# A change to a kernel

A Trainium2 kernel in raw Bass. Each change is traced through the code before it is run; then its result is given, and at the end why.

## The inputs

From the reference program:

~~~python
D_MODEL = 1024
BATCH = 1
SEQ = 512
DEPTH = 2
DEC_BATCH = 8
DEC_SEQ = 1
PAST_LEN = 4096
PAGE_SIZE = 128
ML_HEADS = 4
ML_DH = 128
ML_W = ML_HEADS * ML_DH
GLA_HEADS = 4
GLA_DK = 64
GLA_DV = 128
GLA_KW = GLA_HEADS * GLA_DK
GLA_VW = GLA_HEADS * GLA_DV
GLA_RANK = 16
GLA_TAU = 16.0
POOL_GROUPS = 4
POOL_GDIM = 128
POOL_W = POOL_GROUPS * POOL_GDIM
POOL_WINDOWS = (2, 4, 8, 16)
POOL_BUF = 15
N_BRANCH = 3
CHUNK = 64
D_FF = 2816
N_EXPERTS = 8
TOP_K = 2
D_FF_EXPERT = 1408
N_DENSE = (DEPTH + 1) // 2
N_MOE = DEPTH // 2
EPS = 1e-6
NEG = -1e30
IN_SPLITS = (ML_W, ML_W, ML_W, ML_HEADS, ML_HEADS, ML_W,
             GLA_KW, GLA_KW, GLA_VW, GLA_RANK, GLA_VW,
             POOL_W, N_BRANCH * D_MODEL)
D_IN = sum(IN_SPLITS)
kernel_name = 'hybrid_mlstm_gla_pool_decoder_step'
~~~

The reference program's inputs, by name, type and shape:

~~~text
x_prompt: float32 [1, 512, 1024]
x_sample: float32 [8, 1, 1024]
state_mlstm_C: float32 [2, 8, 4, 128, 128]
state_mlstm_n: float32 [2, 8, 4, 128]
state_mlstm_m: float32 [2, 8, 4]
state_gla_S: float32 [2, 8, 4, 64, 128]
state_pool_buf: float32 [2, 8, 15, 512]
norm1_g: float32 [2, 1024]
w_in: float32 [2, 1024, 7192]
mlstm_if_bias: float32 [2, 2, 4]
mlstm_norm_g: float32 [2, 512]
gla_gate_w: float32 [2, 16, 256]
gla_gate_b: float32 [2, 256]
gla_norm_g: float32 [2, 512]
pool_w: float32 [2, 4, 128, 128]
pool_scale: float32 [2, 512]
w_branch: float32 [2, 3, 512, 1024]
w_out: float32 [2, 1024, 1024]
norm2_g: float32 [2, 1024]
ffn_wg: float32 [1, 1024, 2816]
ffn_wu: float32 [1, 1024, 2816]
ffn_wd: float32 [1, 2816, 1024]
router_w: float32 [1, 1024, 8]
moe_wg: float32 [1, 8, 1024, 1408]
moe_wu: float32 [1, 8, 1024, 1408]
moe_wd: float32 [1, 8, 1408, 1024]
final_norm_g: float32 [1024]
~~~

## The kernel

This version passes the check below. Parts that the changes do not touch are left out, as marked.

~~~python
from contextlib import ExitStack
import numpy as np
import concourse.bass as bass
from concourse import mybir
F32 = mybir.dt.float32
F32R = mybir.dt.float32r
ALU = mybir.AluOpType
ACT = mybir.ActivationFunctionType
AX = mybir.AxisListType
P = 128
DEPTH = 2
D = 1024
KT = D // P
NP_TOK, NS_TOK = 512, 8
T = NP_TOK + NS_TOK
HALF = T // 2
TT = NP_TOK // P
H = 4
DK = 64
WINDOWS = (2, 4, 8, 16)
POOL_BUF = 15
F_TILES = 2816 // P
E = 8
NJ = 16
FE_TILES = 1408 // P
CAP = 168
WIDE = 192
REST = CAP - P
EPS = 1e-6
MASKED = -1e30
Z_SMALL, Z_GK, Z_GQ, Z_GV, Z_Q, Z_K, Z_V, Z_PU, Z_MO = 0, 1, 3, 5, 9, 13, 17, 21, 25
N_GATES = 2 * H + 3 * KT
S_BRANCH = Z_MO + N_GATES
S_OUT = S_BRANCH + KT // 2 * 3
S_MIX = S_OUT + KT
S_DOWN = 2 * F_TILES
S_FFN = S_DOWN + F_TILES
S_JOB = 3 * FE_TILES
LAYER1 = S_MIX + S_FFN
ROUTER = LAYER1 + S_MIX
MOE0 = ROUTER + 1
N_SLABS = MOE0 + E * S_JOB
O_BRANCH = Z_MO + N_GATES
O_OUT = O_BRANCH + KT // 2 * 6
O_MIX = O_OUT + KT
O_DOWN = 2 * F_TILES
O_FFN = O_DOWN + KT
O_LAYER1 = O_MIX + O_FFN
O_ROUTER = O_LAYER1 + O_MIX
RAW = 4
SPL = 3
FF_TILES = 6
FF_TURN = 2 * FF_TILES
FF_TURNS, FF_REST = divmod(F_TILES, FF_TILES)
GATE_PLACES = 6
C_ID, C_ONE, C_NEG, C_KEEP, C_SEL, C_INV, C_IOTA = 0, 128, 256, 384, 512, 1024, 1088
C_PART = C_IOTA + WIDE
C_TIE, C_EPS, C_HM = C_PART + 2 * NJ, C_PART + 2 * NJ + 64, C_PART + 2 * NJ + 65
N_CONST = C_HM + 2
V_N1, V_N2, V_ML, V_GLA, V_GB, V_PS, V_FN, N_VEC = 0, 8, 16, 20, 24, 26, 30, 38
class Steps:
    def __init__(self, sem, **phases):
        self.sem, self.end, n = sem, {}, 0
        for name, k in phases.items():
            n += k
            self.end[name] = n
        self.total = n
    def after(self, name, rep=0):
        return rep * self.total + self.end[name]
JOB_PLACE = [i % RAW for i in range(6 * RAW)] + [i % (RAW - 1) for i in range(S_JOB - 6 * RAW)]
def place(n):
    return n % RAW if n < MOE0 else (MOE0 + JOB_PLACE[(n - MOE0) % S_JOB]) % RAW
def arrivals(n, j=0):
    before = sum(place(m) == place(n) for m in range(n + 1))
    a_turn = range(MOE0, MOE0 + S_JOB) if n >= MOE0 else range(FF_TURN)
    return 16 * before + j * (16 * sum(place(m) == place(n) for m in a_turn))
def turn(n):
    return S_JOB if n >= MOE0 else FF_TURN
def down_slab(f):
    return 3 * f + 4 if f < FE_TILES - 1 else S_JOB - 1
REST_ON_GPSIMD = [2, 3] + [down_slab(f) for f in range(FE_TILES)]
def rest_on_gpsimd(n):
    return n >= MOE0 and (n - MOE0) % S_JOB in REST_ON_GPSIMD
def rests(n, j=0):
    own = rest_on_gpsimd(n)
    return (sum(rest_on_gpsimd(m) == own for m in range(n + 1)) +
            j * (sum(rest_on_gpsimd(m) == own for m in range(MOE0, MOE0 + S_JOB))
                 if n >= MOE0 else FF_TURN))
def slab_before(n):
    return max(m for m in range(n) if place(m) == place(n))
def token_tile(tt):
    return slice(tt * P, (tt + 1) * P)
def branch_out(k):
    return O_BRANCH + k - 2 * H
def decoder(nc, slabs, x_in, vectors, if_bias, gate_w, pool_w, consts, ml_m0, ml_n0, ml_C0,
# ... lines 96 to 98 left out
    def sb(name, shape, dt=F32, where=ctx):
        return where.enter_context(nc.sbuf_tensor(name, shape, dt))
    def sem(name):
        return ctx.enter_context(nc.semaphore(name))
    ps = ctx.enter_context(nc.psum_tensor("ps", [P, 8, 512], F32))
# ... lines 104 to 107 left out
    w_hi = sb("w_hi", [P, SPL, KT, P], F32R)
# ... lines 109 to 159 left out
    S = sb("S", [P, 2, P], where=gla_a)
# ... lines 161 to 228 left out
    J = sb("J", [E, NJ], where=moe)
# ... lines 230 to 236 left out
    G = sb("G", [P, 5, WIDE], F32R, where=moe)
    GT = sb("GT", [P, 2, T], F32R, where=moe)
    hg = sb("hg", [P, KT, 2 * CAP], F32R, where=moe)
# ... lines 240 to 298 left out
    g_ready, gathered, weighed, cw_ready = (sem(n) for n in ("g_ready", "gathered", "weighed", "cw_ready"))
    hg_hi_ready, hg_lo_ready = sem("hg_hi_ready"), sem("hg_lo_ready")
    job_cols, placed, gt_ready = sem("job_cols"), sem("placed"), sem("gt_ready")
    m_sum, m_sig, m_gate, m_up, m_act = (sem(n) for n in ("m_sum", "m_sig", "m_gate", "m_up", "m_act"))
# ... lines 303 to 309 left out
    def evac(o, j=0):
        return emptied[o % 2], j * FF_TILES + (o // 2 + 1)
    def hidden(buf, j, t):
        return buf[:, bass.ds(j * FF_TILES + t, 1)].rearrange("p o t -> p (o t)")
    def gate_slab(f):
        return 3 * f - 1 if f else 0
    def gate_back(l, k):
        at = N_GATES * l + k
        return at % GATE_PLACES, (gate_in[at % GATE_PLACES], 16 * (at // GATE_PLACES + 1))
    def gate_kept(l, k):
        return gate_stored[k % 2], 16 * (N_GATES // 2 * l + k // 2 + 1)
    def split_whole(n, j=0):
        return (lo_ready_gpsimd if rest_on_gpsimd(n) else lo_ready), rests(n, j)
    def out_ps(o):
        return ps[:, 2 * (o % 2):2 * (o % 2) + 2, 0:HALF]
    def gathered_ps(b):
        return ps[:, 2 * b:2 * b + 2, 0:2 * WIDE].rearrange("p b (a c) -> p b a c", a=2)[:, :, :, 0:CAP]
    def hg_part(b, lo):
        return hg[:, 4 * b:4 * b + 4, CAP * lo:CAP * (lo + 1)].rearrange("p (b a) c -> p b a c", a=2)
    def y_ps(ct):
        return ps[0:(P, REST)[ct], 4 + 2 * ct:6 + 2 * ct]
    def halves(ap):
        return ap.rearrange("p (a b) -> p a b", a=2)
    def mixers_done(l):
        return ((po.sem, po.after("y3", l)), (st_S, 16 * (l + 1)), (st_Ss, 32 * (l + 1)),
                (st_C, 16 * H * (l + 1)), (st_nm, 48 * (l + 1)), (st_Cs, 16 * H * (l + 1)),
                (st_ns, 16 * (l + 1)))
# ... lines 337 to 344 left out
        def load(n, j):
            sp.wait_ge(*split_whole(slab_before(n), j))
            sp.dma_start(raw[:, place(n)], slabs[bass.ds(j * FF_TURN + n, 1)].rearrange(
                "o p k c -> p (o k) c")).then_inc(arrived[place(n)], 16)
# ... lines 349 to 380 left out
    def _(pool):
        steps = [0]
        def step(ins):
            ins.then_inc(po.sem, 1)
            steps[0] += 1
            pool.wait_ge(po.sem, steps[0])
        def pool_average(l, gi):
# ... lines 388 to 394 left out
            if gi > 0:
                pool.wait_ge(po.sem, po.after(f"mm{gi - 1}", l))
            step(nc.gpsimd.tensor_scalar(pd[:, 0:NP_TOK], src, 1.0 / w, None, ALU.mult))
            step(tt_op(pd[:, 0:16], src[:, 0:16], inv_count[:, gi], ALU.mult))
# ... lines 399 to 408 left out
        for l in range(DEPTH):
# ... lines 410 to 462 left out
            def branch_rest(t, nth):
                pool.wait_ge(br_hi_ready, 12 * l + nth)
                nc.gpsimd.tensor_tensor(br_lo[:, t], br[:, t], br_hi[:, t].bitcast(F32),
                                        ALU.subtract).then_inc(br_lo_gpsimd, 1)
            for k in range(N_GATES):
                if k == GATE_PLACES:
# ... lines 469 to 481 left out
        def rest(n, j=0):
            pool.wait_ge(hi_ready, j * S_JOB + (n + 1))
            nc.gpsimd.tensor_tensor(w_lo[:, n % SPL], raw[:, place(n)], w_hi[:, n % SPL].bitcast(F32),
                                    ALU.subtract).then_inc(lo_ready_gpsimd, 1)
        pool.wait_ge(h_lo_ready, 8 * 6)
        for buf in (yt_hi, yt_lo):
# ... lines 488 to 497 left out
    def _(act):
        def split_hi(n, j=0):
            act.wait_ge(arrived[place(n)], arrivals(n, j))
            if n >= SPL:
                act.wait_ge(slab_done, j * turn(n) + (n - SPL + 1))
            nc.scalar.activation(w_hi[:, n % SPL], raw[:, place(n)], ACT.Copy).then_inc(hi_ready, 1)
        def out_done(n):
            act.wait_ge(slab_done, n + 1)
        def norm(r, hs, ready):
            if r > 0:
                act.wait_ge(h_lo_ready, 8 * hs)
            for kk in range(KT):
                i = 8 * r + kk
                for s, n in ready(kk):
                    act.wait_ge(s, n)
                if i >= 2:
                    act.wait_ge(squares_used, i - 1)
                nc.scalar.activation(sq[:, kk % 2], x[:, kk], ACT.Square).then_inc(squared, 1)
            if r == 0:
                split_hi(0)
                split_hi(1)
            act.wait_ge(squares_used, 8 * (r + 1))
            if r > 0:
                act.wait_ge(normed, 8 * r)
            nc.scalar.activation(halves(rs[:, 0]), ps[:, 4:6, 0:HALF], ACT.Ln, bias=eps,
                                 scale=1.0 / D).then_inc(rs_steps, 1)
            act.wait_ge(rs_steps, 2 * r + 1)
            nc.scalar.activation(rs[:, 0], rs[:, 0], ACT.Exp, scale=-0.5).then_inc(rs_steps, 1)
            if r < 4:
                for kk in range(KT):
                    act.wait_ge(normed, 8 * r + kk + 1)
                    nc.scalar.activation(h_hi[:, kk], sq[:, kk % 2], ACT.Copy).then_inc(h_hi_ready, 1)
        def inputs(l, nb, ob):
            for i in range(Z_MO):
                n, o = nb + i, ob + i
                split_hi(n + 2)
                if i == Z_SMALL:
# ... lines 535 to 538 left out
                    nc.scalar.activation(halves(row_f[:]), src[32:32 + H], ACT.Identity,
                                         bias=ifb[:, l, 1:2]).then_inc(rows.sem, 1)
                    nc.scalar.activation(halves(glr[:]), src[64:80], ACT.Copy).then_inc(emptied[o % 2], 1)
                    continue
                for first, buf, at in ((Z_GV, gv, 0), (Z_Q, q, 0), (Z_V, v, 0), (Z_PU, br, 8)):
                    if first <= i < first + 4:
                        out_done(n)
                        nc.scalar.activation(halves(buf[:, at + i - first]), out_ps(o),
                                             ACT.Copy).then_inc(emptied[o % 2], 1)
        def gla(l):
            act.wait_ge(g.sem, g.after("loga_pe", l))
# ... lines 550 to 571 left out
            for tt in range(TT):
                act.wait_ge(g.sem, g.after("turn", l))
                nc.scalar.activation(gvt[:, tt], ps[:, 4 + tt], ACT.Copy).then_inc(g.sem, 1)
            fill(1)
            for tt in range(TT):
                act.wait_ge(g.sem, g.after("turnk", l))
                nc.scalar.activation(gkt[:, tt], ps[:, 4 + tt, 0:256], ACT.Copy).then_inc(g.sem, 1)
            fill(1)
            for tt in range(TT):
# ... lines 581 to 583 left out
                nc.scalar.activation(br[:, 4:8, token_tile(tt)],
                                     ps[:, 6, :].rearrange("p (h t) -> p h t", t=P),
                                     ACT.Copy).then_inc(gc.sem, 1)
                fill(1)
            for j in range(2):
                fill(4)
        def mlstm(l):
# ... lines 591 to 601 left out
            for h in range(H):
# ... lines 603 to 605 left out
                nc.scalar.activation(kt[:], ps[:, 4].rearrange("p (a d) -> p a d", d=P),
                                     ACT.Copy).then_inc(ml.sem, 1)
                fill(2)
                at("dm")
# ... lines 610 to 617 left out
                at("out")
                nc.scalar.activation(C_t[:, h], ps[:, 5, 0:P], ACT.Copy).then_inc(ml.sem, 1)
                nc.scalar.activation(n_row[:, h * P:(h + 1) * P], ps[0:1, 5, P:2 * P],
                                     ACT.Copy).then_inc(ml.sem, 1)
                at("cst")
                nc.scalar.activation(den[:], ps[:, 7], ACT.Abs).then_inc(ml.sem, 1)
# ... lines 624 to 628 left out
        def pool_out(l, gi):
            act.wait_ge(po.sem, po.after(f"mm{gi}", l))
            act.wait_ge(st_pu, 16 * (l + 1))
            nc.scalar.activation(halves(br[:, 8 + gi]), ps[:, 4:6, 0:HALF], ACT.Copy,
                                 scale=vec[:, l, V_PS + gi:V_PS + gi + 1]).then_inc(po.sem, 1)
# ... lines 634 to 654 left out
        def fill(k):
            for _ in range(k):
                i, half = divmod(fills[0], 2)
                fills[0] += 1
                if half or i >= N_GATES:
                    continue
                split_hi(fills[1] * LAYER1 + Z_MO + i + 2)
                if i > 0:
                    gate_out(fills[1], i - 1)
        def gate_out(l, i):
            n, o = l * LAYER1 + Z_MO + i, l * O_LAYER1 + Z_MO + i
            out_done(n)
            if i >= 2:
                act.wait_ge(*gate_kept(l, i - 2))
            to = emptied[o % 2] if not H <= i < 2 * H else gate_sig
            nc.scalar.activation(halves(sq[:, i % 2]), out_ps(o), ACT.Sigmoid).then_inc(to, 1)
        def filled(l):
            fill(2 * N_GATES - fills[0])
            gate_out(l, N_GATES - 1)
            for i in range(2):
                act.wait_ge(*gate_kept(l, N_GATES - 2 + i))
        def gates(l):
            for j in (8, 9, 10, 11, 0, 1, 2, 3, 4, 5, 6, 7):
                if j < 8:
                    act.wait_ge(gated, 8 * l + j + 1)
                nc.scalar.activation(br_hi[:, j], br[:, j], ACT.Copy).then_inc(br_hi_ready, 1)
        def merge(l, nb, ob):
            for s in range(KT // 2 * 3):
                split_hi(nb + S_BRANCH + s + 2)
            act.wait_ge(slab_done, nb + S_BRANCH)
            act.wait_ge(mix_steps, 16 * (l + 1))
            for kk in range(KT):
                nc.scalar.activation(h_hi[:, kk], mixed[:, kk], ACT.Copy).then_inc(h_hi_ready, 1)
            for m in range(KT):
                split_hi(nb + S_OUT + m + 2)
        def hidden_tiles(nf, of, j, tiles):
            for t in range(tiles):
                split_hi(nf + 2 * t + 2, j)
                act.wait_ge(slab_done, j * FF_TURN + (nf + 2 * t + 1))
                nc.scalar.activation(halves(sig[:]), out_ps(of + 2 * t), ACT.Sigmoid).then_inc(sig_ready, 1)
                split_hi(nf + 2 * t + 3, j)
                act.wait_ge(*evac(of + 2 * t + 1, j))
                nc.scalar.activation(hidden(a_hi, j, t), af[:, t % 2], ACT.Copy).then_inc(act_hi, 1)
        def feed_forward(nf, of):
            with act.Fori(0, FF_TURNS) as j:
                hidden_tiles(nf, of, j, FF_TILES)
            hidden_tiles(nf, of, FF_TURNS, FF_REST)
            for s in range(F_TILES):
                split_hi(nf + S_DOWN + s + 2)
        def gathered_hi(p):
            act.wait_ge(gathered, p + 1)
            for b in range(2):
                nc.scalar.activation(hg_part(b, 0), gathered_ps(b), ACT.Copy).then_inc(hg_hi_ready, 1)
        def turned(i):
            rws = P if i < 4 else NS_TOK
            for a, (to, ready) in enumerate(((ht_hi, ht_hi_ready), (ht_lo, ht_lo_ready))):
                act.wait_ge(ht_turned, 2 * i + a + 1)
                nc.scalar.activation(to[0:rws, i].rearrange("p (a d) -> p a d", a=2),
                                     ps[0:rws, 2 * a:2 * a + 2], ACT.Copy).then_inc(ready, 1)
        def routing():
            split_hi(ROUTER + 2)
            for i in range(2):
                turned(i)
            act.wait_ge(rt.sem, rt.after("sub"))
            nc.scalar.activation(comb[:], comb[:], ACT.Exp).then_inc(rt.sem, 1)
            for i in range(2, 5):
                turned(i)
        def expert_pass(j):
            s0, f0 = MOE0, j * FE_TILES
            nc.scalar.activation(msig[0:1, 0:1], eps[0:1], ACT.Sigmoid).then_inc(table_loaded, 1)
            for f in range(FE_TILES):
                if f > 0:
                    split_hi(s0 + gate_slab(f) + 2, j)
                act.wait_ge(m_sum, f0 + (f + 1))
                if f == 0:
                    act.wait_ge(table_loaded, j + 1)
                nc.scalar.activation(msig[:], gsum[:], ACT.Sigmoid).then_inc(m_sig, 1)
                split_hi(s0 + gate_slab(f) + 3, j)
                if f > 0:
                    split_hi(s0 + down_slab(f - 1) + 2, j)
                act.wait_ge(m_act, f0 + (f + 1))
                nc.scalar.activation(ma_hi[:, f % 2], ma[:, f % 2], ACT.Copy).then_inc(m_hi, 1)
            split_hi(s0 + down_slab(FE_TILES - 1) + 2, j)
            gathered_hi(j + 1)
            split_hi(s0 + 2, j + 1)
            act.wait_ge(slab_done, j * S_JOB + (s0 + S_JOB))
            act.wait_ge(cw_ready, j * 2 + 2)
            for ct in range(2):
                rws = slice(0, (P, REST)[ct])
                nc.scalar.activation(yt_hi[rws, ct].rearrange("p (a d) -> p a d", a=2), y_ps(ct),
                                     ACT.Copy, scale=cw[rws, ct:ct + 1]).then_inc(yt_hi_ready, 1)
        fills = [0, 0]
        act.wait_ge(loaded, 48)
        for l in range(DEPTH):
            nb, ob = l * LAYER1, l * O_LAYER1
            norm(2 * l, 3 * l, lambda kk: [evac(O_LAYER1 - KT + kk) if l else (x_in_half[kk // 4], 16)])
            inputs(l, nb, ob)
            fills[:] = 0, l
            gla(l)
            mlstm(l)
            filled(l)
            head_norm(l)
            gates(l)
            merge(l, nb, ob)
            norm(2 * l + 1, 3 * l + 2, lambda kk: [evac(ob + O_OUT + kk)])
            if l == 0:
                feed_forward(S_MIX, O_MIX)
            else:
                routing()
                act.wait_ge(rt.sem, rt.after("tables"))
                passes_act = act.value_load(jt[:, NJ:NJ + 1], min_val=E, max_val=NJ - 2)
                split_hi(MOE0 + 2)
                gathered_hi(0)
                with act.Fori(0, passes_act) as j:
                    expert_pass(j)
        norm(4, 6, lambda kk: [] if kk else [(x_added, passes_act * KT + KT)])
    @block.vector
    def _(dve):
        tt_op = nc.vector.tensor_tensor
        ts_op = nc.vector.tensor_scalar
        stt_op = nc.vector.scalar_tensor_tensor
        def split_lo(n, j=0):
            if rest_on_gpsimd(n):
                return
            dve.wait_ge(hi_ready, j * turn(n) + (n + 1))
            tt_op(w_lo[:, n % SPL], raw[:, place(n)], w_hi[:, n % SPL].bitcast(F32),
                  ALU.subtract).then_inc(lo_ready, 1)
        def out_done(n):
            dve.wait_ge(slab_done, n + 1)
        def norm(r, hs):
            gain = vec[:, 1, V_FN:V_FN + KT] if r == 4 else vec[:, r // 2, (V_N1, V_N2)[r % 2]:][:, 0:KT]
            dve.wait_ge(rs_steps, 2 * r + 2)
            for kk in range(KT + 1):
                if kk < KT:
                    if r < 4 and kk >= 2:
                        dve.wait_ge(h_lo_ready, 8 * hs + kk - 1)
                    to = yfin[:, kk] if r == 4 else sq[:, kk % 2]
                    stt_op(to, x[:, kk], gain[:, kk:kk + 1], rs[:, 0], ALU.mult,
                           ALU.mult).then_inc(normed, 1)
                if r < 4 and kk > 0:
                    dve.wait_ge(h_hi_ready, 8 * hs + kk)
                    tt_op(h_lo[:, kk - 1], sq[:, (kk - 1) % 2], h_hi[:, kk - 1].bitcast(F32),
                          ALU.subtract).then_inc(h_lo_ready, 1)
        def inputs(l, nb, ob):
            for i in range(Z_MO):
                n, o = nb + i, ob + i
                split_lo(n + 2)
                for first, last, buf, scale in ((Z_GK, Z_GQ, gk, 1.0), (Z_GQ, Z_GV, gq, DK ** -0.5),
                                                (Z_K, Z_V, k, P ** -0.5)):
                    if first <= i < last:
                        out_done(n)
                        ts_op(halves(buf[:, i - first]), out_ps(o), scale, None,
                              ALU.mult).then_inc(emptied[o % 2], 1)
# ... lines 808 to 885 left out
        def spread(inc, to, rows8):
            inc(tt_op(to, rows8.unsqueeze(1).to_broadcast([NS_TOK, NS_TOK, P]),
                      ident[0:NS_TOK, 0:NS_TOK].unsqueeze(2).to_broadcast([NS_TOK, NS_TOK, P]),
                      ALU.mult))
# ... lines 890 to 1007 left out
        def fill(k):
            for _ in range(k):
                i, half = divmod(fills[0], 2)
                fills[0] += 1
                if half or i >= N_GATES:
                    continue
                split_lo(fills[1] * LAYER1 + Z_MO + i + 2)
                if H < i <= 2 * H:
                    o = fills[1] * O_LAYER1 + Z_MO + i - 1
                    dve.wait_ge(gate_sig, H * fills[1] + i - H)
                    tt_op(halves(sq[:, (i - 1) % 2]), halves(sq[:, (i - 1) % 2]), out_ps(o),
                          ALU.mult).then_inc(emptied[o % 2], 1)
        def gates(l):
            for s, n in mixers_done(l):
                dve.wait_ge(s, n)
            for k in range(2 * H):
# ... lines 1024 to 1030 left out
                if 0 < k <= H:
                    dve.wait_ge(br_hi_ready, 12 * l + 4 + k)
                    tt_op(br_lo[:, k - 1], br[:, k - 1], br_hi[:, k - 1].bitcast(F32),
                          ALU.subtract).then_inc(br_lo_ready, 1)
        def merge(l, nb, ob):
            steps = 16 * l
# ... lines 1037 to 1060 left out
            for kk in range(KT):
                dve.wait_ge(h_hi_ready, 8 * (3 * l + 1) + kk + 1)
                tt_op(h_lo[:, kk], mixed[:, kk], h_hi[:, kk].bitcast(F32), ALU.subtract).then_inc(
                    h_lo_ready, 1)
            for m in range(KT):
# ... lines 1066 to 1069 left out
        def hidden_tiles(nf, of, j, tiles):
            for t in range(tiles):
                o, f = of + 2 * t, j * FF_TILES + (t + 1)
                split_lo(nf + 2 * t + 2, j)
                split_lo(nf + 2 * t + 3, j)
                dve.wait_ge(sig_ready, f)
                tt_op(halves(af[:, t % 2]), out_ps(o), halves(sig[:]), ALU.mult).then_inc(
                    emptied[o % 2], 1)
                dve.wait_ge(*evac(o, j))
                dve.wait_ge(slab_done, j * FF_TURN + (nf + 2 * t + 2))
                tt_op(halves(af[:, t % 2]), halves(af[:, t % 2]), out_ps(o + 1), ALU.mult).then_inc(
                    emptied[(o + 1) % 2], 1)
                dve.wait_ge(act_hi, f)
                tt_op(hidden(a_lo, j, t), af[:, t % 2], hidden(a_hi, j, t).bitcast(F32),
                      ALU.subtract).then_inc(act_lo, 1)
                dve.wait_ge(act_lo, f)
        def feed_forward(nf, of):
# ... lines 1087 to 1090 left out
            for s in range(F_TILES):
                split_lo(nf + S_DOWN + s + 2)
                while m < KT and (F_TILES * (m + 1) - 1) // 8 == s:
                    o = of + O_DOWN + m
                    out_done(nf + S_DOWN + s)
                    tt_op(halves(x[:, m]), halves(x[:, m]), out_ps(o), ALU.add).then_inc(
                        emptied[o % 2], 1)
                    m += 1
        def prepare(p):
            nc.vector.tensor_copy(pcol[:], postj[:, bass.ds(p, 1)].rearrange("p o t -> p (o t)")).then_inc(g_ready, 1)
            nc.vector.tensor_copy(ccol[:], combj[:, bass.ds(p, 1)].rearrange("p o t -> p (o t)")).then_inc(g_ready, 1)
            dve.wait_ge(g_ready, p * 7 + 2)
            for tt in range(5):
                rws = P if tt < 4 else NS_TOK
                ts_op(G[0:rws, tt], iota[0:rws], pcol[0:rws, tt:tt + 1], None, ALU.is_equal).then_inc(
                    g_ready, 1)
        def gathered_lo(p):
            for b in range(2):
                dve.wait_ge(hg_hi_ready, p * 2 + (b + 1))
                tt_op(hg_part(b, 1), gathered_ps(b), hg_part(b, 0).bitcast(F32),
                      ALU.subtract).then_inc(hg_lo_ready, 1)
        def routing():
            split_lo(ROUTER + 2)
            at = lambda name, more=0: dve.wait_ge(rt.sem, rt.after(name) + more)
            inc = lambda ins: ins.then_inc(rt.sem, 1)
            out_done(ROUTER)
            inc(nc.vector.tensor_copy(halves(lrow[:]), out_ps(O_ROUTER)[0:E]))
            at("turn")
            inc(nc.vector.memset(lt[:], 0.0))
            at("zero")
            inc(nc.vector.tensor_copy(lt[:, 0:4], ps[:, 4, 0:4 * E].rearrange("p (t e) -> p t e", e=E)))
            inc(nc.vector.tensor_copy(lt[0:NS_TOK, 4], ps[0:NS_TOK, 4, 4 * E:5 * E]))
            at("lt")
# ... lines 1124 to 1191 left out
        def addends(b):
            return ps[:, b, 0:2 * CAP].rearrange("p (a c) -> p c a", a=2)
        def scattered_in(j):
            for m in range(KT):
                dve.wait_ge(scattered, j * KT + (m + 1))
                b = 4 + 2 * (m % 2)
                tt_op(halves(x[:, m]), halves(x[:, m]), ps[:, b:b + 2, 0:HALF], ALU.add).then_inc(
                    x_added, 1)
        def expert_pass(j):
            s0, f0 = MOE0, j * FE_TILES
            for f in range(FE_TILES):
                if f > 0:
                    split_lo(s0 + gate_slab(f) + 2, j)
                dve.wait_ge(slab_done, j * S_JOB + (s0 + gate_slab(f) + 1))
                b = 2 * (f % 2)
                nc.vector.tensor_reduce(gsum[:], addends(b), AX.X, ALU.add).then_inc(m_sum, 1)
                dve.wait_ge(m_sig, f0 + (f + 1))
                tt_op(ma[:, f % 2], gsum[:], msig[:], ALU.mult).then_inc(m_gate, 1)
                if f != 1:
                    split_lo(s0 + gate_slab(f) + 3, j)
                if f == 0:
                    nc.vector.tensor_copy(Jb[:], J[:, bass.ds(j, 1)].to_broadcast([E, P])).then_inc(
                        job_cols, 1)
                    nc.vector.tensor_copy(places[:], part_index[:, bass.ds(j, 1)].rearrange(
                        "p o t -> p (o t)")).then_inc(job_cols, 1)
                if f == 1:
                    scattered_in(j)
                    dve.wait_ge(placed, j + 1)
                    dve.wait_ge(job_cols, j * 2 + 2)
                    for ct in range(2):
                        ts_op(halves(GT[:, ct]), ps[:, 4:6, 0:HALF], places[:, ct:ct + 1], None,
                              ALU.is_equal).then_inc(gt_ready, 1)
                    dve.wait_ge(weighed, j + 1)
                    for ct in range(2):
                        rws = slice(0, (P, REST)[ct])
                        nc.vector.tensor_copy(cw[rws, ct:ct + 1], ps[rws, 6, 400 + ct:401 + ct]).then_inc(
                            cw_ready, 1)
                    split_lo(s0 + gate_slab(f) + 3, j)
                dve.wait_ge(slab_done, j * S_JOB + (s0 + gate_slab(f) + 2))
                nc.vector.tensor_reduce(usum[:], addends(b + 1), AX.X, ALU.add).then_inc(m_up, 1)
                dve.wait_ge(m_up, f0 + (f + 1))
                tt_op(ma[:, f % 2], ma[:, f % 2], usum[:], ALU.mult).then_inc(m_act, 1)
                if f > 0:
                    split_lo(s0 + down_slab(f - 1) + 2, j)
                lo_of_act(f, f0)
                if f == 5:
                    prepare(j + 1)
            split_lo(s0 + down_slab(FE_TILES - 1) + 2, j)
            gathered_lo(j + 1)
            split_lo(s0 + 2, j + 1)
            for ct in range(2):
                rws = slice(0, (P, REST)[ct])
                dve.wait_ge(yt_hi_ready, j * 2 + (ct + 1))
                wide = yt_hi[rws, ct].bitcast(F32).rearrange("p (a d) -> p a d", a=2)
                stt_op(yt_lo[rws, ct].rearrange("p (a d) -> p a d", a=2), y_ps(ct),
                       cw[rws, ct:ct + 1], wide, ALU.mult, ALU.subtract).then_inc(yt_lo_ready, 1)
            dve.wait_ge(yt_lo_ready, j * 2 + 4)
        def lo_of_act(f, f0):
            dve.wait_ge(m_hi, f0 + (f + 1))
            tt_op(ma_lo[:, f % 2], ma[:, f % 2], ma_hi[:, f % 2].bitcast(F32), ALU.subtract).then_inc(
                m_lo, 1)
        fills = [0, 0]
        split_lo(0)
        split_lo(1)
        dve.wait_ge(loaded, 48)
        for half in x_in_half:
            dve.wait_ge(half, 16)
        for l in range(DEPTH):
            nb, ob = l * LAYER1, l * O_LAYER1
            norm(2 * l, 3 * l)
# ... lines 1262 to 1267 left out
            mlstm_decode(l)
            fill(2 * N_GATES - fills[0])
            gates(l)
            merge(l, nb, ob)
            norm(2 * l + 1, 3 * l + 2)
            if l == 0:
                feed_forward(S_MIX, O_MIX)
            else:
                routing()
                passes_dve = dve.value_load(jt[:, NJ:NJ + 1], min_val=E, max_val=NJ - 2)
                prepare(0)
                split_lo(MOE0 + 2)
                gathered_lo(0)
                with dve.Fori(0, passes_dve) as j:
                    expert_pass(j)
                scattered_in(passes_dve)
        norm(4, 6)
    @block.tensor
    def _(pe):
        mm = nc.tensor.matmul
        def exact(out, a, b, start=True, stop=True):
            return mm(out, a, b, start=start, stop=stop, skip_group_check=True)
        def tile_product(out, slot, tile, in_hi, in_lo, kk, first, last):
            for wgt_part, in_part, ends in ((w_hi, in_hi, 0), (w_hi, in_lo, 0), (w_lo, in_hi, 1)):
                for hf in range(2):
                    ins = mm(out[:, hf], wgt_part[:, slot, tile], in_part[:, kk, HALF * hf:HALF * (hf + 1)],
                             start=first and not ends and in_part is in_hi, stop=last and bool(ends))
            return ins
        def slab_ready(n, j=0):
            pe.wait_ge(*split_whole(n, j))
        def out_free(o, j=0):
            if o >= 2:
                pe.wait_ge(*evac(o - 2, j))
        def slab_to_out(n, o, in_hi, in_lo, norm=None, j=0):
            slab_ready(n, j)
            out_free(o, j)
            for kk in range(KT):
                if norm is not None:
                    pe.wait_ge(h_lo_ready, 8 * norm + kk + 1)
                ins = tile_product(out_ps(o), n % SPL, kk, in_hi, in_lo, kk, kk == 0, kk == KT - 1)
            ins.then_inc(slab_done, 1)
        def mean_squares(r, bank_free):
            for s, n in bank_free:
                pe.wait_ge(s, n)
            for kk in range(KT):
                pe.wait_ge(squared, 8 * r + kk + 1)
                for hf in range(2):
                    ins = exact(ps[:, 4 + hf, 0:HALF], ones, sq[:, kk % 2, HALF * hf:HALF * (hf + 1)],
                                kk == 0, kk == KT - 1)
                ins.then_inc(squares_used, 1)
# ... lines 1318 to 1462 left out
        def head_norm(l):
            pe.wait_ge(po.sem, po.after("y3", l))
            for t in range(8):
                i = 8 * l + t
                pe.wait_ge(hn_sq, i + 1)
                if t >= 2:
                    pe.wait_ge(hn_ln, i - 1)
                for hf in range(2):
                    ins = exact(ps[:, 4 + 2 * (t % 2) + hf, 0:HALF], ones,
                                sq[:, t % 2, HALF * hf:HALF * (hf + 1)])
                ins.then_inc(hn_ssq, 1)
# ... lines 1474 to 1487 left out
        def merge(l, nb, ob):
            for mp in range(KT // 2):
                for s, outs in enumerate(((0, 1), (0, 1), (2, 2))):
                    n, o = nb + S_BRANCH + 3 * mp + s, ob + O_BRANCH + 6 * mp + 2 * s
                    slab_ready(n)
                    for i, branch in enumerate(outs):
                        if mp == 0 and s == 0:
                            pe.wait_ge(*((br_lo_ready, H * (l + 1)), (br_lo_gpsimd, 2 * H * (l + 1)))[branch])
                        out_free(o + i)
                        for kk in range(4):
                            ins = tile_product(out_ps(o + i), n % SPL, 4 * i + kk, br_hi, br_lo,
                                               4 * branch + kk, kk == 0, kk == 3)
                        ins.then_inc((first_out_done, slab_done)[i], 1)
            for m in range(KT):
                slab_to_out(nb + S_OUT + m, ob + O_OUT + m, h_hi, h_lo, None if m else 3 * l + 1)
        def feed_forward(nf, of):
# ... lines 1504 to 1507 left out
                slab_to_out(nf + i, of + i, h_hi, h_lo, None, FF_TURNS)
            pe.wait_ge(act_lo, F_TILES)
            for s in range(F_TILES):
                n = nf + S_DOWN + s
                slab_ready(n)
                for tile in range(8):
                    m, f = divmod(8 * s + tile, F_TILES)
                    o = of + O_DOWN + m
                    if f == 0:
                        out_free(o)
                    ins = tile_product(out_ps(o), n % SPL, tile, a_hi, a_lo, f, f == 0, f == F_TILES - 1)
                ins.then_inc(slab_done, 1)
        def gather(p):
            pe.wait_ge(g_ready, p * 7 + 7)
            for m in range(KT):
                out = ps[:, m // 2, WIDE * (m % 2):WIDE * (m % 2 + 1)]
                for tt in range(5):
                    rws = P if tt < 4 else NS_TOK
                    for part in (ht_hi, ht_lo):
                        ins = mm(out, part[0:rws, tt, m * P:(m + 1) * P], G[0:rws, tt],
                                 start=m % 2 == 0 and tt == 0 and part is ht_hi, stop=True,
                                 skip_group_check=True)
            ins.then_inc(gathered, 1)
        def weigh(j):
            pe.wait_ge(job_cols, j * 2 + 2)
            pe.wait_ge(x_added, j * KT + (KT - 1))
            for hf in range(2):
                ins = exact(ps[:, 4 + hf, 0:HALF], Jb[:], lrow[:, HALF * hf:HALF * (hf + 1)])
            ins.then_inc(placed, 1)
            pe.wait_ge(x_added, j * KT + KT)
            for ct in range(2):
                c = slice(P * ct, min(CAP, P * (ct + 1)))
                for tt in range(5):
                    rws = P if tt < 4 else NS_TOK
                    ins = exact(ps[0:c.stop - c.start, 6, 400 + ct:401 + ct], G[0:rws, tt, c].bitcast(F32),
                                ccol[0:rws, tt:tt + 1], tt == 0, tt == 4)
            ins.then_inc(weighed, 1)
        def routing():
            slab_to_out(ROUTER, O_ROUTER, h_hi, h_lo, 5)
            at = lambda name: pe.wait_ge(rt.sem, rt.after(name))
            at("logits")
            for i in range(5):
                rws = P if i < 4 else NS_TOK
                ins = nc.tensor.transpose(ps[0:rws, 4, E * i:E * (i + 1)], lrow[:, P * i:P * i + rws],
                                          ident[0:E, 0:E])
            ins.then_inc(rt.sem, 1)
            for i in range(5):
                rws = P if i < 4 else NS_TOK
                for b, part, taken in ((0, h_hi, ht_hi_ready), (2, h_lo, ht_lo_ready)):
                    if i > 0:
                        pe.wait_ge(taken, i)
                    for kk in range(KT):
                        ins = nc.tensor.transpose(
                            ps[0:rws, b + kk // 4, P * (kk % 4):P * (kk % 4 + 1)],
                            part[:, kk, P * i:P * i + rws].bitcast(F32), ident)
                    ins.then_inc(ht_turned, 1)
            at("comb")
            for i in range(4):
                nc.tensor.transpose(ps[0:E, 4, P * i:P * (i + 1)], sel_t[:, i], ident)
                nc.tensor.transpose(ps[0:E, 5, P * i:P * (i + 1)], comb[:, i], ident)
            nc.tensor.transpose(ps[0:E, 6, 0:NS_TOK], sel_t[0:NS_TOK, 4], ident[0:NS_TOK, 0:NS_TOK])
            nc.tensor.transpose(ps[0:E, 6, NS_TOK:2 * NS_TOK], comb[0:NS_TOK, 4],
                                ident[0:NS_TOK, 0:NS_TOK]).then_inc(rt.sem, 1)
            at("pass3")
            exact(ps[0:E, 7, 0:1], keep_mask[0:E, 0:E], passes[:, 0:1]).then_inc(rt.sem, 1)
            at("shift")
            for i in range(5):
                rws = P if i < 4 else NS_TOK
                exact(ps[0:rws, 4, NJ * i:NJ * (i + 1)], lrow[:, P * i:P * i + rws], J[:])
                exact(ps[0:rws, 5, NJ * i:NJ * (i + 1)], crow[:, P * i:P * i + rws], J[:])
            exact(ps[0:1, 6, 0:NJ], part_index[0:E, 0, 0:1], J[:])
            exact(ps[0:1, 6, NJ:NJ + 1], ones[0:E, 0:1], passes[:, 0:1]).then_inc(rt.sem, 1)
            at("tables")
        def slab_ready_of(j, i):
            pe.wait_ge(*split_whole(MOE0 + i, j))
        def scatter(j):
            pe.wait_ge(yt_lo_ready, j * 2 + 2)
            pe.wait_ge(gt_ready, j * 2 + 2)
            for m in range(KT):
                if m >= 2:
                    pe.wait_ge(x_added, j * KT + (m - 1))
                for i, (ct, part) in enumerate(((0, yt_hi), (0, yt_lo), (1, yt_hi), (1, yt_lo))):
                    rws = slice(0, (P, REST)[ct])
                    for hf in range(2):
                        ins = mm(ps[:, 4 + 2 * (m % 2) + hf, 0:HALF], part[rws, ct, m * P:(m + 1) * P],
                                 GT[rws, ct, HALF * hf:HALF * (hf + 1)], start=i == 0, stop=i == 3)
                ins.then_inc(scattered, 1)
        def expert_pass(j):
            s0, f0 = MOE0, j * FE_TILES
            def gate_or_up(f, i):
                s = gate_slab(f) + i
                slab_ready_of(j, s)
                out = ps[:, 2 * (f % 2) + i]
                for kk in range(KT):
                    mm(out[:, 0:2 * CAP], w_hi[:, (s0 + s) % SPL, kk], hg[:, kk], start=kk == 0,
                       stop=False, skip_group_check=True)
                    ins = mm(out[:, 0:WIDE], w_lo[:, (s0 + s) % SPL, kk], hg[:, kk, 0:WIDE],
                             start=False, stop=kk == KT - 1, skip_group_check=True)
                ins.then_inc(slab_done, 1)
            def down(f):
                s = down_slab(f)
                slab_ready_of(j, s)
                pe.wait_ge(m_lo, f0 + (f + 1))
                for ct in range(2):
                    c = slice(P * ct, min(CAP, P * (ct + 1)))
                    for a, (t, w) in enumerate(((ma_hi, w_hi), (ma_hi, w_lo), (ma_lo, w_hi))):
                        for hf in range(2):
                            ins = mm(y_ps(ct)[:, hf], t[:, f % 2, c],
                                     w[:, (s0 + s) % SPL, 4 * hf:4 * hf + 4],
                                     start=f == 0 and a == 0, stop=f == FE_TILES - 1 and a == 2)
                ins.then_inc(slab_done, 1)
            pe.wait_ge(hg_lo_ready, j * 2 + 2)
            for f in range(FE_TILES):
                if f >= 2:
                    pe.wait_ge(m_act, f0 + (f - 1))
                gate_or_up(f, 0)
                gate_or_up(f, 1)
                if f == 1:
                    scatter(j)
                    weigh(j)
                    pe.wait_ge(gt_ready, j * 2 + 4)
                    pe.wait_ge(cw_ready, j * 2 + 2)
                if f > 0:
                    down(f - 1)
            pe.wait_ge(m_act, f0 + FE_TILES)
            gather(j + 1)
            down(FE_TILES - 1)
        fills = [0, 0]
        pe.wait_ge(loaded, 48)
        for l in range(DEPTH):
            nb, ob = l * LAYER1, l * O_LAYER1
            mean_squares(2 * l, [])
            for i in range(Z_MO):
                slab_to_out(nb + i, ob + i, h_hi, h_lo, None if i else 3 * l)
            fills[:] = 0, l
            gla(l, ob)
            gla_decode(l)
            mlstm(l)
            mlstm_decode(l)
            fill(2 * N_GATES - fills[0])
            head_norm(l)
            merge(l, nb, ob)
            mean_squares(2 * l + 1, [])
            if l == 0:
                feed_forward(S_MIX, O_MIX)
            else:
                routing()
                passes_pe = pe.value_load(jt[:, NJ:NJ + 1], min_val=E, max_val=NJ - 2)
                pe.wait_ge(ht_hi_ready, 5)
                pe.wait_ge(ht_lo_ready, 5)
                gather(0)
                with pe.Fori(0, passes_pe) as j:
                    expert_pass(j)
                scatter(passes_pe)
        mean_squares(4, [(x_added, passes_pe * KT + KT)])
    ctx.close()
def _tiles(w):
    kk, m = w.shape
    return w.reshape(kk // P, P, m // P, P).transpose(2, 1, 0, 3)
def _columns(w, groups):
    return [w[:, c:c + P].reshape(-1, P, P).transpose(1, 0, 2) for c in groups]
def _slabs(a):
    out = []
# ... lines 1671 to 1726 left out
def _vector(v):
    return v.reshape(-1, P).T
def kernel(**inputs):
# ... lines 1730 to 1759 left out
    for name in arrays:
        arrays[name] = np.ascontiguousarray(arrays[name])
        args.append(nc.dram_tensor(name, arrays[name].shape, F32, kind="ExternalInput").ap())
    for name, shape in outs.items():
        args.append(nc.dram_tensor(name, shape, F32, kind="ExternalOutput").ap())
    args.append(nc.dram_tensor("gates_kept", (DEPTH, N_GATES, P, T), F32).ap())
# ... lines 1766 to 1779 left out
~~~

## The check

Each version is built for the chip and then run in the instruction-level simulator with its race detector on. The run must end, and the outputs must be finite and agree with the reference within bounds. A version can fail by a data race, a semaphore race, a deadlock, NaN or inf, wrong values, a read of memory that it has not written, or a refusal by the build. The simulator fills memory that was never written with NaN and refuses most reads of bytes that still belong to an earlier tile.

## Change 1, to the kernel above

~~~diff
--- before.py
+++ after.py
@@ -701,10 +701,9 @@
             hidden_tiles(nf, of, FF_TURNS, FF_REST)
             for s in range(F_TILES):
                 split_hi(nf + S_DOWN + s + 2)
-        def gathered_hi(p):
-            act.wait_ge(gathered, p + 1)
-            for b in range(2):
-                nc.scalar.activation(hg_part(b, 0), gathered_ps(b), ACT.Copy).then_inc(hg_hi_ready, 1)
+        def gathered_hi(p, b):
+            act.wait_ge(gathered, p * 2 + (2 - b))
+            nc.scalar.activation(hg_part(b, 0), gathered_ps(b), ACT.Copy).then_inc(hg_hi_ready, 1)
         def turned(i):
             rws = P if i < 4 else NS_TOK
             for a, (to, ready) in enumerate(((ht_hi, ht_hi_ready), (ht_lo, ht_lo_ready))):
@@ -735,7 +734,7 @@
                 act.wait_ge(m_act, f0 + (f + 1))
                 nc.scalar.activation(ma_hi[:, f % 2], ma[:, f % 2], ACT.Copy).then_inc(m_hi, 1)
             split_hi(s0 + down_slab(FE_TILES - 1) + 2, j)
-            gathered_hi(j + 1)
+            gathered_hi(j + 1, 1)
             split_hi(s0 + 2, j + 1)
             act.wait_ge(slab_done, j * S_JOB + (s0 + S_JOB))
             act.wait_ge(cw_ready, j * 2 + 2)
@@ -743,6 +742,7 @@
                 rws = slice(0, (P, REST)[ct])
                 nc.scalar.activation(yt_hi[rws, ct].rearrange("p (a d) -> p a d", a=2), y_ps(ct),
                                      ACT.Copy, scale=cw[rws, ct:ct + 1]).then_inc(yt_hi_ready, 1)
+            gathered_hi(j + 1, 0)
         fills = [0, 0]
         act.wait_ge(loaded, 48)
         for l in range(DEPTH):
@@ -764,7 +764,8 @@
                 act.wait_ge(rt.sem, rt.after("tables"))
                 passes_act = act.value_load(jt[:, NJ:NJ + 1], min_val=E, max_val=NJ - 2)
                 split_hi(MOE0 + 2)
-                gathered_hi(0)
+                gathered_hi(0, 1)
+                gathered_hi(0, 0)
                 with act.Fori(0, passes_act) as j:
                     expert_pass(j)
         norm(4, 6, lambda kk: [] if kk else [(x_added, passes_act * KT + KT)])
@@ -1104,11 +1105,10 @@
                 rws = P if tt < 4 else NS_TOK
                 ts_op(G[0:rws, tt], iota[0:rws], pcol[0:rws, tt:tt + 1], None, ALU.is_equal).then_inc(
                     g_ready, 1)
-        def gathered_lo(p):
-            for b in range(2):
-                dve.wait_ge(hg_hi_ready, p * 2 + (b + 1))
-                tt_op(hg_part(b, 1), gathered_ps(b), hg_part(b, 0).bitcast(F32),
-                      ALU.subtract).then_inc(hg_lo_ready, 1)
+        def gathered_lo(p, b):
+            dve.wait_ge(hg_hi_ready, p * 2 + (2 - b))
+            tt_op(hg_part(b, 1), gathered_ps(b), hg_part(b, 0).bitcast(F32),
+                  ALU.subtract).then_inc(hg_lo_ready, 1)
         def routing():
             split_lo(ROUTER + 2)
             at = lambda name, more=0: dve.wait_ge(rt.sem, rt.after(name) + more)
@@ -1237,7 +1237,7 @@
                 if f == 5:
                     prepare(j + 1)
             split_lo(s0 + down_slab(FE_TILES - 1) + 2, j)
-            gathered_lo(j + 1)
+            gathered_lo(j + 1, 1)
             split_lo(s0 + 2, j + 1)
             for ct in range(2):
                 rws = slice(0, (P, REST)[ct])
@@ -1246,6 +1246,7 @@
                 stt_op(yt_lo[rws, ct].rearrange("p (a d) -> p a d", a=2), y_ps(ct),
                        cw[rws, ct:ct + 1], wide, ALU.mult, ALU.subtract).then_inc(yt_lo_ready, 1)
             dve.wait_ge(yt_lo_ready, j * 2 + 4)
+            gathered_lo(j + 1, 0)
         def lo_of_act(f, f0):
             dve.wait_ge(m_hi, f0 + (f + 1))
             tt_op(ma_lo[:, f % 2], ma[:, f % 2], ma_hi[:, f % 2].bitcast(F32), ALU.subtract).then_inc(
@@ -1277,7 +1278,8 @@
                 passes_dve = dve.value_load(jt[:, NJ:NJ + 1], min_val=E, max_val=NJ - 2)
                 prepare(0)
                 split_lo(MOE0 + 2)
-                gathered_lo(0)
+                gathered_lo(0, 1)
+                gathered_lo(0, 0)
                 with dve.Fori(0, passes_dve) as j:
                     expert_pass(j)
                 scattered_in(passes_dve)
@@ -1517,9 +1519,9 @@
                         out_free(o)
                     ins = tile_product(out_ps(o), n % SPL, tile, a_hi, a_lo, f, f == 0, f == F_TILES - 1)
                 ins.then_inc(slab_done, 1)
-        def gather(p):
+        def gather(p, b):
             pe.wait_ge(g_ready, p * 7 + 7)
-            for m in range(KT):
+            for m in range(4 * b, 4 * b + 4):
                 out = ps[:, m // 2, WIDE * (m % 2):WIDE * (m % 2 + 1)]
                 for tt in range(5):
                     rws = P if tt < 4 else NS_TOK
@@ -1598,11 +1600,13 @@
                 s = gate_slab(f) + i
                 slab_ready_of(j, s)
                 out = ps[:, 2 * (f % 2) + i]
-                for kk in range(KT):
-                    mm(out[:, 0:2 * CAP], w_hi[:, (s0 + s) % SPL, kk], hg[:, kk], start=kk == 0,
+                for kk in (4, 5, 6, 7, 0, 1, 2, 3):
+                    if s == 0 and kk % 4 == 0:
+                        pe.wait_ge(hg_lo_ready, j * 2 + (1 if kk else 2))
+                    mm(out[:, 0:2 * CAP], w_hi[:, (s0 + s) % SPL, kk], hg[:, kk], start=kk == 4,
                        stop=False, skip_group_check=True)
                     ins = mm(out[:, 0:WIDE], w_lo[:, (s0 + s) % SPL, kk], hg[:, kk, 0:WIDE],
-                             start=False, stop=kk == KT - 1, skip_group_check=True)
+                             start=False, stop=kk == 3, skip_group_check=True)
                 ins.then_inc(slab_done, 1)
             def down(f):
                 s = down_slab(f)
@@ -1616,22 +1620,22 @@
                                      w[:, (s0 + s) % SPL, 4 * hf:4 * hf + 4],
                                      start=f == 0 and a == 0, stop=f == FE_TILES - 1 and a == 2)
                 ins.then_inc(slab_done, 1)
-            pe.wait_ge(hg_lo_ready, j * 2 + 2)
             for f in range(FE_TILES):
                 if f >= 2:
                     pe.wait_ge(m_act, f0 + (f - 1))
                 gate_or_up(f, 0)
-                gate_or_up(f, 1)
                 if f == 1:
                     scatter(j)
                     weigh(j)
+                gate_or_up(f, 1)
+                if f == 1:
                     pe.wait_ge(gt_ready, j * 2 + 4)
                     pe.wait_ge(cw_ready, j * 2 + 2)
                 if f > 0:
                     down(f - 1)
-            pe.wait_ge(m_act, f0 + FE_TILES)
-            gather(j + 1)
+            gather(j + 1, 1)
             down(FE_TILES - 1)
+            gather(j + 1, 0)
         fills = [0, 0]
         pe.wait_ge(loaded, 48)
         for l in range(DEPTH):
@@ -1655,7 +1659,8 @@
                 passes_pe = pe.value_load(jt[:, NJ:NJ + 1], min_val=E, max_val=NJ - 2)
                 pe.wait_ge(ht_hi_ready, 5)
                 pe.wait_ge(ht_lo_ready, 5)
-                gather(0)
+                gather(0, 1)
+                gather(0, 0)
                 with pe.Fori(0, passes_pe) as j:
                     expert_pass(j)
                 scatter(passes_pe)
~~~

### Trace

1. Hunks in order.
- ScalarE `gathered_hi(p, b)`: one half per call, banks 2b and 2b+1, wait `gathered >= p*2 + (2-b)`.
- ScalarE pass tail: half 1 at the old place, half 0 after the `yt_hi` copies; the prologue calls (0,1) then (0,0).
- VectorE `gathered_lo(p, b)`: wait `hg_hi_ready >= p*2 + (2-b)`; same placement, half 0 after the `yt_lo_ready` wait.
- TensorE `gather(p, b)`: m in 4b..4b+3, banks `m // 2`; `gathered` rises twice per pass.
- `gate_or_up`: kk order 4..7, 0..3; `hg_lo_ready` waits moved inside for s == 0; `start=kk == 4`, `stop=kk == 3`.
- TensorE pass: head wait on `hg_lo_ready` removed; `scatter` and `weigh` moved before `gate_or_up(1, 1)`; `pe.wait_ge(m_act, f0 + FE_TILES)` removed; tail is `gather(j+1, 1)`, `down(10)`, `gather(j+1, 0)`; prologue split.

2. Counts. `gathered` reaches 2p+1 after half 1 and 2p+2 after half 0. `gathered_hi(p, 1)` waits 2p+1 and `(p, 0)` waits 2p+2. Both copying engines run half 1 then half 0, so `hg_hi_ready` and `hg_lo_ready` step the same way: p=0 gives 1, 2; p=1 gives 3, 4; p=8 gives 17, 18. Each semaphore has one incrementing engine, so each value names one instruction.

3. Accumulation flags. In `gather`, `start=m % 2 == 0 and tt == 0 and part is ht_hi` still fires at m = 4, 6 (banks 2, 3) and m = 0, 2 (banks 0, 1). In `gate_or_up` the first matmul issued is kk=4 on `w_hi`, and it carries `start`. Operands, shapes and memories are unchanged, so nothing new is illegal.

4. Can `gather(j+1, 1)` overwrite banks 2, 3 while VectorE still reads them? FE_TILES = 11. Odd f uses banks 2, 3, last at f=9. At f=10 TensorE runs `down(9)`, which waits `m_lo >= f0 + 10`. That increment comes from `lo_of_act(9)`, after `m_hi`, after `m_act` for f=9. The `m_act` instruction was issued behind `dve.wait_ge(m_up, f0 + 10)` and `dve.wait_ge(m_sig, f0 + 10)`, which follow both `tensor_reduce` reads of `addends(2)` and `addends(3)`. The `m_lo` wait in `down(9)` therefore covers both banks.

5. Banks 0, 1 for `gather(j+1, 0)`, which lost the `m_act` wait. f=10 uses banks 0, 1. `down(10)` precedes it and waits `m_lo >= f0 + 11`, which by the chain of step 4 follows the f=10 reduces. The removed wait is implied.

6. Writes of `hg` against TensorE's reads. `hg[:, kk]` is last read by `gate_or_up(10, 1)`. `gathered` rides on a later matmul, and the Trainium skill, "PSUM — Partial Sum Buffer", states that matmuls start and complete in program order. The writes of `hg_part(1, ·)` behind `gathered >= 2j+3` thus come after those reads. `G` is read until `gather(j+1, 0)` and `weigh(j+1)`, and is rewritten at f=5 of pass j+1, after VectorE's wait `weighed >= j+2`.

7. The next pass's first gate, s=0, writes bank 0. Does the kk=4 matmul wait for the readers of bank 0? The lines are `if s == 0 and kk % 4 == 0: pe.wait_ge(hg_lo_ready, j * 2 + (1 if kk else 2))`. At kk=4 the wait is 2j+1, which covers only half 1 (banks 2, 3). The matmul `mm(out[:, 0:2 * CAP], ..., start=kk == 4)` then writes `ps[:, 0, 0:336]` on all partitions.

8. What does bank 0 hold at that moment? `gather(j, 0)`, issued just before, wrote m=0 at columns 0:192 and m=1 at 192:384. `gathered_ps(0)` reads columns 0:168 and 192:360 of banks 0 and 1, first on ScalarE, then on VectorE. VectorE's read completes at `hg_lo_ready` = 2j+2, and TensorE waits for that value only at kk=0, after eight matmuls for kk=4..7 have written bank 0.

9. Run j=0. TensorE does `gather(0, 1)` (gathered=1) and `gather(0, 0)` (gathered=2), then enters the loop at `gate_or_up(0, 0)`.
- `slab_ready_of(0, 0)`: slab MOE0 is not in `REST_ON_GPSIMD` (2, 3, 4, 7, ...), so the wait is on `lo_ready` from a `split_lo(MOE0)`. VectorE's printed `split_lo(ROUTER + 2)` and `split_lo(MOE0 + 2)` stand before `gathered_lo(0, 1)`, and the lines that issue `split_lo(ROUTER + 1)` are left out. The prologue between `gathered_lo(0, 0)` and the loop contains no `split_lo`, so this wait carries no order from the half-0 reads.
- The second wait is `hg_lo_ready >= 1`, from `gathered_lo(0, 1)`, which stands before `gathered_lo(0, 0)` on VectorE and depends only on `gathered_hi(0, 1)`.
- Neither wait follows `gathered_hi(0, 0)` or `gathered_lo(0, 0)`. The write to bank 0 and both reads of bank 0 are unordered, on the same bytes.

10. Middle and last trips. For j=4 the slab wait is met by `split_lo(s0 + down_slab(9) + 2, 3)`: down_slab(9) = 31, 31 + 2 = 33 = S_JOB, the next pass's slab 0, issued at f=10 of pass 3. The `hg_lo_ready >= 9` wait is met by `gathered_lo(4, 1)`. `gathered_hi(4, 0)` comes later on ScalarE, behind two `yt_hi` copies. The gap is wider than in the prologue, and it recurs in every pass up to the last. The Trainium skill, "PSUM — Partial Sum Buffer", counts a TensorE write with a ScalarE or VectorE read in one bank and quadrant as a collision. If the write comes first, `hg[:, 0:2]` also receives gate sums.

11. Remaining places.
- Bank 1, `gate_or_up(0, 1)`: it is issued after the kk=0 wait for 2j+2, so it is covered.
- Banks 2, 3 at f=1: they are issued after the 2j+1 wait.
- Moved `scatter(j)`: it waits `yt_lo_ready >= 2j+2`, `gt_ready >= 2j+2` and `x_added`. VectorE reaches `scattered_in(j)` after `slab_done` for slab 2, given by `gate_or_up(1, 0)`, which precedes `scatter`. ScalarE's f=1 sigmoid needs only `split_hi(s0 + 4)` with `slab_done` for slab 1, and `m_sum`. Slab 3, needed next by `gate_or_up(1, 1)`, has its `split_hi` at f=0 and its rest on GpSimd. No cycle forms.
- Tail: `gathered_hi(j+1, 1)` needs `gather(j+1, 1)`, which needs `prepare` from f=5. `down(10)` needs slab 32, split at f=10 (`gate_slab(10) + 3`), and `m_lo`. `gather(j+1, 0)` waits only on `g_ready`. Each wait is met by an earlier instruction.

12. Weighing. Counts, flags, the removed `m_act` wait and the reordered scatter close on printed lines, and no deadlock appears. One fault stands on every schedule: the kk=4 matmul of `gate_or_up(0, 0)` writes bank 0 behind `hg_lo_ready >= 2j+1`, while the half-0 copies reading bank 0 are covered only by 2j+2. It is first met at j=0, before any wrong value could reach an output. The race detector is expected to report a data race on `ps` bank 0 between TensorE and ScalarE or VectorE.

Verdict before the run: it fails with a data race (chance of passing: 3 in 100).

### Result

The version failed with a data race.

~~~text
PsumBankConflict: PSUM bank conflict (core 0): Activation READ(ps) and the earlier PE WRITE(ps) both use PSUM bank 0, partitions 0-31, and nothing orders them: the earlier instruction is PE instruction #11470 and engine Activation is only synchronized with PE instructions through #11462.
Prior Instruction I-17084 :  PE Matmult out=[dt.float32@ps_set:[[4096, 128], [1, 192]]] in=[dt.float32r@hg_set+2352:[[2688, 128], [1, 192]], dt.float32r@w_lo_set+2944:[[3072, 128], [1, 128]]] start_tensor_calc=False stop_tensor_calc=False tile_size=(128, 128) tile_position=(0, 0) 
Current Instruction I-3290 : ACT Activation wait:S[gathered]>=2 out=[dt.float32r@hg_set:[[2688, 128], [336, 4], [1, 168]]] in=[dt.float32@ps_set:[[4096, 128], [512, 2], [192, 2], [1, 168]], 0, 1, 0] func=ActivationFunctionType.Copy  update:S[hg_hi_ready]++1
~~~

## Trying a fix

Steps 7 to 9 found it: the Activation read waiting `gathered>=2` is the prologue's `gathered_hi(0, 0)`. The PE write, #11470, is a `w_lo` matmul of `gate_or_up(0, 0)` into bank 0; Activation is synchronized only through #11462. A repair must put `hg_lo_ready >= j * 2 + 2` before the first matmul.

~~~diff
--- before.py
+++ after.py
@@ -1602,6 +1602,6 @@
                 out = ps[:, 2 * (f % 2) + i]
                 for kk in (4, 5, 6, 7, 0, 1, 2, 3):
-                    if s == 0 and kk % 4 == 0:
-                        pe.wait_ge(hg_lo_ready, j * 2 + (1 if kk else 2))
+                    if s == 0 and kk == 4:
+                        pe.wait_ge(hg_lo_ready, j * 2 + 2)
                     mm(out[:, 0:2 * CAP], w_hi[:, (s0 + s) % SPL, kk], hg[:, kk], start=kk == 4,
                        stop=False, skip_group_check=True)
~~~

The value 2j+2 follows both copies of half 0, and half 1 before them, so banks 0 to 3 are free before the first gate. Both gathers are issued earlier, so no cycle forms. The split gather, the deferred copies and the moved scatter stay; only the gate's start ahead of half 0 goes, since its output bank holds that half. The remaining risk is a fault hidden in the reordered tail or scatter; their printed waits appear to hold. Chance of passing: 93 in 100.

The patched version passed the check.

The run confirms that waiting for 2j+2 before kk=4 orders both reads of bank 0 ahead of its first write; the patched version was not run on a chip. It cures the fault and gives up starting the first gate during the half-0 copies. The cause's "must put" is too strong: the rule needs those reads finished, and copying banks 0 and 1 out first would let a lower count show that. The kk order no longer serves an overlap.

## Why change 1 failed

The rule comes from the Trainium skill, "PSUM — Partial Sum Buffer": two engines on one bank and quadrant at once raise a collision error, and reads can return wrong data, so a chip can go wrong here too. Before the change, `pe.wait_ge(hg_lo_ready, j * 2 + 2)` at the head of the pass kept every gate matmul behind the copies out of all four banks.

The trace in hindsight. Steps 7 to 9 decided it, and they hold. Step 9 rested partly on left-out lines for the split of slab MOE0; the message confirms that no order came from there. The recurrence in later passes (step 10) was not run, since the failing run stopped in the first pass. The patched version keeps the moved `scatter` and `weigh`, the tail order and the removed `m_act` wait, and passes, which agrees with steps 4, 5 and 11 in the simulator. No second fault showed.

To carry over. When one wait is split into per-half waits inside a matmul loop, check each wait twice: for the operand that the matmul reads, and for the earlier readers of the PSUM bank that it writes. The first matmul of a new group into a bank must be ordered after every earlier copy out of that bank in the quadrants that it writes.
